# A change to a kernel

A Trainium2 kernel in raw Bass. Each change is traced through the code before it is run; then its result is given, and at the end why.

## The inputs

From the reference program:

~~~python
D_MODEL = 1024
BATCH = 1
SEQ = 128
DEPTH = 2
DEC_BATCH = 1
DEC_SEQ = 512
PAST_LEN = 128
GRID_W = 64
MIX_WIDTH = D_MODEL
CONV_CH = D_MODEL // 4
HYENA_CH = D_MODEL // 4
FOURIER_CH = D_MODEL // 4
HEAD_DIM = 64
N_Q_HEADS = (D_MODEL // 4) // HEAD_DIM
N_KV_HEADS = N_Q_HEADS // 2
Q_PER_KV = N_Q_HEADS // N_KV_HEADS
ATT_CH = N_Q_HEADS * HEAD_DIM
IN_COLS = 2 * CONV_CH + 3 * HYENA_CH + FOURIER_CH + (N_Q_HEADS + 2 * N_KV_HEADS) * HEAD_DIM
CONV_WIDTH = 31
SHORT_WIDTH = 3
HYENA_ORDER = 2
HYENA_EMB = 33
HYENA_FFN = 64
HYENA_DECAY_TARGET = 1e-2
HYENA_FAST_PCT = 0.3
HYENA_SLOW_PCT = 1.5
HYENA_SHIFT = 0.05
WINDOW = 128
ATT_BLOCK = 128
ROPE_BASE = 10000.0
N_GROUPS = 4
EXPERTS_PER_GROUP = 8
N_EXPERTS = N_GROUPS * EXPERTS_PER_GROUP
TOP_K = 2
D_EXPERT = 256
MOE_BLOCK = 256
N_MOD = 6
EPS = 1e-6
NEG_INF = -1e30
kernel_name = "hybrid_prefix_diffusion_trunk_step"
~~~

The reference program's inputs, by name, type and shape:

~~~text
x_prompt: float32 [1, 128, 1024]
x_sample: float32 [1, 512, 1024]
cache_k: float32 [1, 2, 128, 2, 64]
cache_v: float32 [1, 2, 128, 2, 64]
c: float32 [1, 1024]
c_ctx: float32 [1024]
ada_w: float32 [2, 1024, 6144]
ada_b: float32 [2, 6144]
norm1_g: float32 [2, 1024]
norm2_g: float32 [2, 1024]
w_in: float32 [2, 1024, 2048]
conv_dw_w: float32 [2, 31, 256]
conv_dw_b: float32 [2, 256]
conv_ln_g: float32 [2, 256]
conv_ln_b: float32 [2, 256]
hy_short_w: float32 [2, 3, 768]
hy_short_b: float32 [2, 768]
hy_fw1: float32 [2, 33, 64]
hy_fb1: float32 [2, 64]
hy_freq1: float32 [2, 64]
hy_fw2: float32 [2, 64, 64]
hy_fb2: float32 [2, 64]
hy_freq2: float32 [2, 64]
hy_fw3: float32 [2, 64, 1024]
hy_fb3: float32 [2, 1024]
hy_d: float32 [2, 2, 256]
attn_sink: float32 [2, 4]
w_out: float32 [2, 1024, 1024]
router_coarse_w: float32 [2, 1024, 4]
router_coarse_b: float32 [2, 4]
router_fine_w: float32 [2, 1024, 32]
router_fine_b: float32 [2, 32]
exp_gate: float32 [2, 32, 1024, 256]
exp_up: float32 [2, 32, 1024, 256]
exp_down: float32 [2, 32, 256, 1024]
norm_f_g: float32 [1024]
~~~

## The kernel

This version passes the check below. Parts that the changes do not touch are left out, as marked.

~~~python
import numpy as np
import concourse.bass as bass
from concourse import mybir
from contextlib import ExitStack
F32 = mybir.dt.float32
I32 = mybir.dt.int32
U32 = mybir.dt.uint32
ALU = mybir.AluOpType
ACT = mybir.ActivationFunctionType
AX = mybir.AxisListType
P = 128
D = 1024
# ... lines 13 to 15 left out
NT = T // P
DEPTH = 2
# ... lines 18 to 24 left out
NG, EPG, NE, FE = 4, 8, 32, 256
TOPK = 2
SLOTS = 2
# ... lines 28 to 30 left out
BR = 64
HALF = D // 2
NTHR = -(-T // BR)
NOVER = (T * TOPK - 1) // BR
NBLK = -(-(NE + NOVER) // SLOTS) * SLOTS
NSTAT = NE - 2 * SLOTS
# ... lines 37 to 89 left out
def trunk(nc, io, out):
    ctx = ExitStack()
    with ctx:
        def sem(name):
            return ctx.enter_context(nc.semaphore(name))
        def sb(name, shape, dt=F32):
            return ctx.enter_context(nc.sbuf_tensor(name, shape, dt))
        def at(base, off, *dims):
            n = int(np.prod(dims))
            v = base[:, off:off + n]
            if len(dims) == 1:
                return v
            names = "abcde"[:len(dims)]
            return v.rearrange("p (" + " ".join(names) + ") -> p " + " ".join(names),
                               **{x: d for x, d in zip(names[1:], dims[1:])})
        X = sb("X", [P, NT, D])
# ... lines 106 to 146 left out
        wgt_ = sb("wgt", [P, 2, NT])
        wgt = [wgt_[:, q, :] for q in range(2)]
        work = sb("work", [P, 8192])
        hflat = hT[:, :, :].rearrange("p k t -> p (k t)")
        yflat = yT[:, :, :].rearrange("p k t -> p (k t)")
# ... lines 152 to 179 left out
        feo = at(yflat, 0, 2, 2, 2, CH)
        fA = at(yflat, 2560, 2, 2, T)
        fm = at(yflat, 0, 2, T)
# ... lines 183 to 189 left out
        evod = [at(b, 2560, NT, 2, CH) for b in (yflat, hflat)]
        knew = at(yflat, 0, 2, NT, CH)
# ... lines 192 to 195 left out
        adarow = at(work, 7168, HALF)
        nbrow = [at(work, 5760 + l * P, P)[0:8 * KC, :] for l in range(DEPTH)]
        xn = [at(work, 2048, D), at(work, 6144, D)]
# ... lines 199 to 205 stand in the diff
        sg = at(work, 6144, SLOTS, FE)
        hid = at(work, 6656, SLOTS, FE)
        he = at(work, 7168, SLOTS, 2, BR)
        ycomb = [at(work, 2 * D * t, TOPK, D) for t in range(NT - 1)] + [at(yflat, 0, TOPK, D)]
        nfb = at(hflat, 2 * UNIT, D)
# ... lines 211 to 214 left out
        R = [0]
        def rt(*dims):
            o = R[0]
            R[0] += int(np.prod(dims))
            return at(yflat, o, *dims)
        ohs = at(work, 6144, 2 * NT, P)
        lg = at(work, 7680, NT, 36)
        ebt = at(work, 2 * D, NE, NE)
        R[0] = 0
# ... lines 224 to 232 left out
        gexp = kept(NT, NG)
# ... lines 234 to 239 left out
        before = kept(NT + 1, NE)
        assert R[0] <= 1120, R
        R[0] = 0
        gsum = rt(NT)
        ediff = rt(NT)
        emx = rt(NT)
        eden = rt(NT)
        ohr = rt(2 * NT, NE)
        over = rt(NE)
        cum = rt(NE)
        exc = rt(NE)
        thr = rt(NTHR)
        selr = rt(2, NT)
        sele = rt(2, NT)
        flo = rt(2, NT)
# ... lines 255 to 260 stand in the diff
        assert R[0] <= 3072, R
        ebi = sb("ebi", [P, NBLK], I32)
# ... lines 263 to 268 stand in the diff
        G_dram = nc.dram_tensor("g_scratch", (DEPTH, 2, 2, 2, HALF), F32, kind="Internal").ap()
        H_dram = nc.dram_tensor("h_scratch", (T, D), F32, kind="Internal").ap()
        K_dram = nc.dram_tensor("k_scratch", (2 * DEPTH, P, 2 * NT * CH), F32, kind="Internal").ap()
        Y_dram = nc.dram_tensor("y_scratch", (T * TOPK, D), F32, kind="Internal").ap()
# ... lines 273 to 290 left out
        dchain = sem("dchain")
# ... lines 292 to 358 left out
        gate_out = sem("gate_out")
        gate_in = sem("gate_in")
        wo_mm = sem("wo_mm")
        x_mid = sem("x_mid")
        hs_mm = sem("hs_mm")
        hs_ev = sem("hs_ev")
# ... lines 365 to 367 left out
        ro_exp = sem("ro_exp")
# ... lines 369 to 371 left out
        ro_tab = sem("ro_tab")
        ro_1h = sem("ro_1h")
# ... lines 374 to 379 stand in the diff
        xt_mm = sem("xt_mm")
        xe_ok = sem("xe_ok")
# ... lines 382 to 386 left out
        y_mm = sem("y_mm")
        ye_ok = sem("ye_ok")
# ... lines 389 to 391 left out
        d_yout = [sem(f"d_yout{s}") for s in range(SLOTS)]
        d_ic = sem("d_ic")
        d_xt = sem("d_xt")
        d_xe = sem("d_xe")
        d_g = sem("d_g")
        d_sg = sem("d_sg")
        d_hm = sem("d_hm")
        d_ht = sem("d_ht")
        d_he = sem("d_he")
        d_y = sem("d_y")
        d_ye = sem("d_ye")
        nop = sem("nop")
        over_range = range(d_wg[0].num, nop.num + 1)
        assert len(over_range) == 19, "the semaphores of the overflow loop lie in one range"
# ... lines 406 to 412 stand in the diff
        y_fin = sem("y_fin")
        per_layer = {s.num: n for s, n in (
# ... lines 415 to 421 left out
            (at_t, 20), (at_te, 20), (at_pv, 5), (at_o, 20), (yd_ok, 5),
            (hy_lay, 3), (hy_phase, 2), (hy_sine, 2), (hy_f, 10), (hy_raw, 10), (hy_abs, 10), (hy_eo, 10), (hy_norm, 2),
# ... lines 424 to 436 stand in the diff
        def wbuf(j, *dims):
            return at(ring[:, j % 4, :], 0, *dims)
        def w_count(l, j):
            return 16 * (2 + 3 * l + j // 4) + 16 * ((j % 4 == 3) * l + (j == OUT_U + 3)) + l * 32 * uses(0, gu_units, j % 4, NSTAT)
# ... lines 441 to 453 left out
        def dn_count(l, n):
            q = dn_slot(l, n)
            earlier = 16 * l * uses(0, dn_units, q, NSTAT) if q < SLOTS else 16 * apos.count(4)
# ... lines 457 to 476 left out
        def filter_parameters(eng, l):
            for dst, src in (
# ... lines 479 to 487 left out
                eng.dma_start(dst, src).then_inc(fpar_in, 16)
        @block.sync
        def _(sp):
# ... lines 491 to 512 left out
            def out_unit(l, j):
# ... lines 514 to 517 left out
                if j == 3:
                    w = io["w_out"][l][3 * CH:4 * CH, :].rearrange("(g r d) n -> g d r n", g=2, r=2)
                    for g in range(2):
                        sp.dma_start(wbuf(OUT_U + j, 2, D)[g * HD:(g + 1) * HD], w[g]).then_inc(w_full[j % 4], 16)
                    return
                w = io["w_out"][l].rearrange("(i p) n -> p i n", p=P)
                sp.dma_start(wbuf(OUT_U + j, 2, D), w[:, 2 * j:2 * j + 2, :]).then_inc(w_full[j % 4], 16)
# ... lines 525 to 531 left out
                    sp.dma_start(qkrot[32 * b:32 * b + 32, :, :], qkraw[32 * (b ^ 1):32 * (b ^ 1) + 32, :, 0:LS]).then_inc(at_rot, 16)
            def gates_out(l):
                sp.wait_ge(mods_ok, nth(l, mods_ok, 8))
# ... lines 535 to 542 stand in the diff
            sp.dma_start(X[:, 0:4, :], io["x_sample"][0].rearrange("(t p) d -> p t d", p=P)).then_inc(x_in, 16)
            sp.dma_start(X[:, 4, :], io["x_prompt"][0]).then_inc(x_in, 16)
            for dst, name in ((win, "win"), (fwd_s, "fwd_s"), (fwd_p, "fwd_p")):
                table(dst, name, win_in)
            for p in range(8):
                ada_piece(p)
            for l in range(DEPTH):
                if l == 0:
                    in_unit(l, 0)
                    in_unit(l, 1)
                    for dst, name in ((mix_p, "mix_p"), (mix_c, "mix_c"), (mix_s, "mix_s")):
                        table(dst, name, tab_in)
# ... lines 555 to 559 left out
                if l == 0:
                    for dst, name in ((rope, "rope"), (inv_p, "inv_p"), (iota, "iota")):
                        table(dst, name, tab_in)
# ... lines 563 to 589 left out
                if l == 0:
                    for p in range(27, 33):
# ... lines 592 to 598 stand in the diff
                        ada_piece(p)
                def gate_up_in(n, e, done):
# ... lines 601 to 605 left out
                def gate_up_next(n):
                    gate_up_in(n, l * NE + n, gu_sem(l, n) if n < NSTAT else d_wg[n % SLOTS])
                def down_next(n):
                    down_in(n, l * NE + n, dn_sem(l, n) if n < NSTAT else d_wd[n % SLOTS])
# ... lines 610 to 617 left out
                sp.wait_ge(wo_mm, nth(l, wo_mm, 10))
                gate_up_next(0)
                down_next(0)
# ... lines 621 to 627 stand in the diff
                for n in range(NSTAT + SLOTS - ahead_d):
                    if n + ahead_d == NSTAT and l > 0:
                        sp.wait_ge(over_clear, l)
                    if n + ahead_g < NSTAT + SLOTS:
                        sp.wait_ge(g_mm, nth(l, g_mm, n + 1))
                        gate_up_next(n + ahead_g)
                    sp.wait_ge(y_mm, nth(l, y_mm, n + 1))
                    down_next(n + ahead_d)
                sp.wait_ge(ro_tab, l + 1)
                turns = sp.value_load(nturn[0:1, 0:1], min_val=SLOTS, max_val=(NBLK - NSTAT) // SLOTS)
                with sp.Fori(1, turns) as j:
                    for s in range(SLOTS):
                        e = sp.value_load(ebi[0:1, bass.ds(j * SLOTS + (s + NSTAT), 1)], min_val=0, max_val=NE - 1)
                        sp.wait_ge(d_g, j * SLOTS + (s - 1))
                        gate_up_in(NSTAT + s, l * NE + e, d_wg[s])
                        sp.wait_ge(d_y, j * SLOTS + (s - 1))
# ... lines 644 to 650 stand in the diff
                    sp.wait_ge(d_yout[s], turns * 16 + 16)
                yrow = Y_dram.rearrange("(t p k) d -> t p (k d)", p=P, k=TOPK)
                for t in range(NT):
                    sp.dma_start(ycomb[t].rearrange("p k d -> p (k d)"), yrow[t]).then_inc(yc_in[t], 16)
                if l + 1 < DEPTH:
                    in_unit(l + 1, 0)
                    in_unit(l + 1, 1)
                if l + 1 < DEPTH:
                    sp.wait_ge(over_done, 4 * (l + 1))
                    sp.sem_clear(over_range)
                    sp.sem_inc(over_clear)
            for t in range(NT):
                sp.wait_ge(y_fin, t + 1)
                dst = out["y_sample"][0, t * P:(t + 1) * P, :] if t < 4 else out["y_prompt"][0]
                sp.dma_start(dst, X[:, t, :]).then_inc(out_st, 16)
# ... lines 666 to 668 left out
        def _(pool):
            def parameters(l):
                for dst, src in (
# ... lines 672 to 683 left out
                    pool.dma_start(dst, src).then_inc(par_in, 16)
# ... lines 685 to 708 left out
            for l in range(DEPTH):
                for r0, name in ((0, "ada_b"), (6 * KC, "norm1_g"), (7 * KC, "norm2_g")):
                    src = io[name][l].rearrange("(r p) -> r p", p=P)
                    pool.dma_start(nbrow[l][r0:r0 + src.shape[0], :], src).then_inc(cond_in, 16)
# ... lines 713 to 729 left out
            for l in range(DEPTH):
# ... lines 731 to 762 left out
                for n in range(NSTAT):
# ... lines 764 to 769 left out
                    pool.wait_ge(ye_ok, nth(l, ye_ok, n + 1))
# ... lines 771 to 776 left out
                turns = pool.value_load(nturn[0:1, 0:1], min_val=SLOTS, max_val=(NBLK - NSTAT) // SLOTS)
                with pool.Fori(0, turns) as j:
                    for s in range(SLOTS):
                        pool.wait_ge(d_xg[s], j * 16 + 16)
                        pool.sem_inc(nop)
                        pool.wait_ge(d_yout[s], j * 16 + 16)
                        pool.sem_inc(nop)
                        pool.tensor_copy(icol[:, s, 0:1], tabs[:, 0, bass.ds(j * SLOTS + (SLOTS + s + NSTAT), 1)])
                        pool.tensor_copy(icol[:, s, 1:2], tabs[:, 1, bass.ds(j * SLOTS + (s + NSTAT), 1)]).then_inc(d_ic, 1)
                        pool.wait_ge(d_ic, j * SLOTS + (s + 1))
                        pool.sem_inc(nop)
                        pool.wait_ge(d_xt, j * SLOTS + (s + 1))
                        pool.sem_inc(nop)
                        gather_rows(s, icol[:, s, 0:1], d_xg[s])
                        pool.wait_ge(d_ye, j * SLOTS + (s + 2))
                        pool.sem_inc(nop)
                        scatter_rows(s, icol[:, s, 1:2], d_yout[s])
                for s in range(SLOTS):
                    pool.wait_ge(d_xg[s], turns * 16 + 16)
                    pool.sem_inc(nop)
                    pool.wait_ge(d_yout[s], turns * 16 + 16)
                    pool.sem_inc(nop)
                if l + 1 < DEPTH:
                    pool.dma_reset(over_range)
                    pool.sem_inc(over_done)
# ... lines 802 to 804 left out
        def _(pe):
# ... lines 806 to 883 left out
            def columns_of_x(l, n, t, banks):
# ... lines 885 to 887 left out
                for q in range(2):
                    for i in range(4):
                        k, dst = 4 * q + i, ps[:, banks[q], i * P:(i + 1) * P]
# ... lines 891 to 920 left out
            for l in range(DEPTH):
# ... lines 922 to 1143 left out
                def rows_of_h(t):
                    for q in range(2):
                        for i in range(4):
                            last = tr(ps[:, 2 + q, i * P:(i + 1) * P], hT[:, 4 * q + i, t * P:(t + 1) * P], ident)
                        last.then_inc(hs_mm, 1)
# ... lines 1149 to 1151 left out
                for t in range(NT):
                    for h in range(2):
                        n = 2 * t + h
                        if n >= 4:
                            pe.wait_ge(x_mid, nth(l, x_mid, 2 * (n - 4) + 1))
                        for k in range(KC):
                            last = mm(ps[:, (4, 6, 7, 0)[n % 4], :], yT[:, k, t * P:(t + 1) * P],
                                      wo[k // 2][:, k % 2, h * HALF:(h + 1) * HALF], start=(k == 0), stop=(k == KC - 1))
                            if k == KC - 1:
                                last.then_inc(wo_mm, 1)
# ... lines 1162 to 1171 left out
                        if h == 0 and t >= 1:
                            if t >= 2:
                                pe.wait_ge(hs_ev, nth(l, hs_ev, 2 * (t - 1)))
# ... lines 1175 to 1182 left out
                pe.wait_ge(hs_ev, nth(l, hs_ev, 2 * (NT - 1)))
                rows_of_h(NT - 1)
                pe.wait_ge(ro_oh, l + 1)
                pe.wait_ge(x_mid, nth(l, x_mid, 20))
# ... lines 1187 to 1189 left out
                pe.wait_ge(hs_ev, nth(l, hs_ev, 10))
                for n in range(2 * NT):
                    if n % NT == 0:
# ... lines 1193 to 1198 stand in the diff
                        last = tr(ps[:, 0, k * P:(k + 1) * P], xg[:, s, k * P:(k + 1) * P], ident)
                    return last
                def gate_up(s, n):
                    w = [units[i].rearrange("p (k f) -> p k f", k=KC) for i in gu_units[l][gu_slot(l, n)]]
                    for k in range(KC):
                        h, kb = k // 4, k % 4
                        for q in range(2):
                            last = mm(ps[BR * q:BR * q + BR, 1, 0:FE], xe[:, s, kb, BR * h:BR * h + BR], w[q][:, k, :],
                                      start=(k == 0), stop=(k == KC - 1))
                    return last
                def hidden_in(s):
                    for k in range(2):
                        last = tr(ps[:, 2, k * BR:(k + 1) * BR], hid[BR:P, s, k:FE:2], ident[BR:P, BR:P])
                    return last
                def down(s, n):
                    wd = units[dn_units[l][dn_slot(l, n)]].rearrange("p (k d) -> p k d", k=2)
                    for k in range(2):
                        for h in range(2):
                            last = mm(ps[BR * h:BR * h + BR, 3, :], he[:, s, k, :], wd[:, k, HALF * h:HALF * h + HALF],
# ... lines 1218 to 1221 left out
                for n in range(NSTAT):
# ... lines 1223 to 1252 left out
                    if n or l:
                        pe.wait_ge(ye_ok, nth(l, ye_ok, n))
                    down(s, n).then_inc(y_mm, 1)
                pe.wait_ge(ye_ok, nth(l, ye_ok, NSTAT))
                if l > 0:
                    pe.wait_ge(over_clear, l)
                turns = pe.value_load(nturn[0:1, 0:1], min_val=SLOTS, max_val=(NBLK - NSTAT) // SLOTS)
                pe.wait_ge(d_xg[0], 16)
                rows_in(0).then_inc(d_xt, 1)
                with pe.Fori(0, turns) as j:
                    for s in range(SLOTS):
                        i = j * SLOTS + (s + 1)
                        pe.wait_ge(d_xe, i)
                        pe.wait_ge(d_wg[s], j * 32 + 32)
                        gate_up(s, NSTAT + s).then_inc(d_g, 1)
# ... lines 1268 to 1273 left out
                        pe.sem_inc(nop)
# ... lines 1275 to 1277 left out
                        pe.wait_ge(d_ye, i)
                        down(s, NSTAT + s).then_inc(d_y, 1)
                pe.wait_ge(d_ye, turns * SLOTS + 1)
                if l + 1 < DEPTH:
                    pe.sem_inc(over_done)
# ... lines 1283 to 1291 left out
        def _(act):
            A = nc.scalar.activation
            def scaled_rows(l, n, t):
                act.wait_ge(st_dg, norm_event(l, n, t) + 1)
                rows = ycomb[t][:, 1, :] if l and n == 0 else xn[t % 2]
                A(rows, X[:, t, :], ACT.Copy, scale=stat[:, 2, n, t:t + 1]).then_inc(xn_ok, 1)
            def statistics(l, n, t, out_):
                e = norm_event(l, n, t)
                A(out_, X[:, t, :], ACT.Square, accum_out=stat[:, 0, n, t:t + 1]).then_inc(st_sq, 1)
                act.wait_ge(st_sq, e + 1)
                A(stat[:, 1, n, t:t + 1], stat[:, 0, n, t:t + 1], ACT.Sqrt, bias=epsc[:, :], scale=1.0 / D).then_inc(st_rt, 1)
            def modulate(l, n, t, bank):
# ... lines 1304 to 1306 left out
                for i in range(4):
                    last = A(hT[:, i, t * P:(t + 1) * P], ps[:, bank, i * P:(i + 1) * P], ACT.Identity,
                             scale=gain[:, l, n, i, g:g + 1], bias=mods[:, l, 2 * n, i, g:g + 1])
                last.then_inc(h_act, 1)
            def ada_rows(l, b):
                act.wait_ge(a_used, 24 * l + 8 * b + 8)
                r0, r1 = ((0, P), (64, P), (0, 64))[b]
                A(adarow[r0:r1, :], ps[r0:r1, 5, :], ACT.Copy).then_inc(row_ev, 1)
# ... lines 1315 to 1323 left out
            def filter_even(l, o, f):
# ... lines 1325 to 1328 left out
                A(ek[l][:, f, :, :], ps[:, FB, :].rearrange("p (q c) -> p q c", q=2), ACT.Copy).then_inc(hy_es, 1)
            def filter_store(l, o):
# ... lines 1331 to 1334 left out
                A(knew[:, :, 4, :], ps[:, FB, :].rearrange("p (q c) -> p q c", q=2), ACT.Copy).then_inc(hy_ke, 1)
# ... lines 1336 to 1346 left out
            def raw_rows(t):
                act.wait_ge(n_mm, 2 * t + 1)
                A(hT[:, 0:4, t * P:(t + 1) * P], ps[:, (0, 2)[t % 2], :].rearrange("p (k t) -> p k t", k=4), ACT.Copy).then_inc(h_act, 1)
# ... lines 1350 to 1378 left out
            for l in range(DEPTH):
# ... lines 1380 to 1396 left out
                for t in range(NT):
                    act.wait_ge(fo_x, nth(l, fo_x, t + 1))
                    A(fX[:, t, :], ps[:, t, 0:CH], ACT.Copy).then_inc(fo_xe, 1)
# ... lines 1400 to 1419 left out
                A(kraw[:, 0:LS], ps[:, 4, :], ACT.Copy).then_inc(at_ev, 1)
                A(kraw[:, LS:T], ps[:, 2, P:2 * P], ACT.Copy).then_inc(at_ev, 1)
                act.wait_ge(at_mm, nth(l, at_mm, 4))
                A(vtok[:, 0:4, :], ps[:, 6, :].rearrange("p (t c) -> p t c", t=4), ACT.Copy).then_inc(at_ev, 1)
                act.wait_ge(at_mm, nth(l, at_mm, 5))
                A(vtok[:, 4, :], ps[:, 7, P:2 * P], ACT.Copy)
                A(kvo[:, :, :], ps[:, 7, 0:256].rearrange("p (q c) -> p q c", q=2), ACT.Copy).then_inc(at_ev, 1)
                for c in range(2):
                    act.wait_ge(fo_b, nth(l, fo_b, c + 1))
                    A(fm[:, c, 0:LS], ps[:, 3 + c, :], ACT.Copy)
                    A(fm[:, c, LS:T], ps[:, 5 + c, 0:LP], ACT.Copy).then_inc(fo_be, 1)
# ... lines 1431 to 1437 left out
                for m in range(6):
                    last = A(u[m][:, LS:T], ps[:, (3, 6)[m // 4], m % 4 * P:(m % 4 + 1) * P], ACT.Identity,
                             scale=tap(m, 1), bias=tap(m, 3))
# ... lines 1441 to 1456 left out
                def middle_tap(m):
                    act.wait_ge(hy_u, nth(l, hy_u, m + 2))
                    A(u[m][:, 0:LS], ps[:, 7, :], ACT.Identity, scale=tap(m, 1), bias=tap(m, 3)).then_inc(hy_u1, 1)
# ... lines 1460 to 1463 left out
                for i in range(NT):
                    nk = (3, 4, 4, 3, 1)[i]
                    for h in range(4):
# ... lines 1467 to 1469 left out
                        A(probT[:, h, 0:nk * P], ps[:, 4 + h % 2, 0:nk * P], ACT.Copy).then_inc(at_te, 1)
# ... lines 1471 to 1476 left out
                for o in range(2):
                    for c in range(2):
                        act.wait_ge(hy_zt, nth(l, hy_zt, 2 * o + c + 1))
                        A(zs[:, 0:4, c * P:(c + 1) * P], ps[:, c, :].rearrange("p (t c) -> p t c", t=4), ACT.Copy)
                        A(zs[:, 4, c * P:(c + 1) * P], ps[:, 2 + c, 0:P], ACT.Copy).then_inc(hy_z, 1)
                    for f in range(2):
                        act.wait_ge(hy_fz, nth(l, hy_fz, 3 * o + 2 + f))
                        A(ez[:, f, :, :], ps[:, 2 * f, :].rearrange("p (q c) -> p q c", q=2), ACT.Copy).then_inc(hy_ez, 1)
# ... lines 1485 to 1487 left out
                def store_rows(t):
                    for q in range(2):
                        act.wait_ge(hs_mm, nth(l, hs_mm, 2 * t + q + 1))
                        if q == 0 and (l or t >= 2):
                            act.wait_ge(hs_st[t % 2], nth(l, hs_st[t % 2], 16 * (t // 2)))
                        A(htok[:, t % 2, :].rearrange("p (b k a) -> p k a b", b=KC, k=KC)[:, 4 * q:4 * q + 4, :, :],
                          ps[:, 2 + q, :].rearrange("p (k a b) -> p k a b", k=4, b=KC), ACT.Copy).then_inc(hs_ev, 1)
                    act.wait_ge(hs_ev, nth(l, hs_ev, 2 * t + 2))
                    act.dma_start(H_dram[t * P:(t + 1) * P, :], htok[:, t % 2, :]).then_inc(hs_st[t % 2], 16)
                for t in range(NT):
                    act.wait_ge(x_mid, nth(l, x_mid, 4 * t + 4))
# ... lines 1499 to 1511 left out
                A(gexp[:, :, :], gt[:, :, :], ACT.Exp).then_inc(ro_exp, 1)
                act.wait_ge(ro_sub, nth(l, ro_sub, 2))
                A(emx[:, :], ediff[:, :], ACT.Exp).then_inc(ro_exp, 1)
# ... lines 1515 to 1520 left out
                def rows_out(s):
                    return A(xe[:, s, :, :], ps[:, 0, :].rearrange("p (k t) -> p k t", k=4), ACT.Copy)
                act.wait_ge(xt_mm, nth(l, xt_mm, 1))
                rows_out(0).then_inc(xe_ok, 1)
                for n in range(NSTAT):
                    s = n % SLOTS
                    act.wait_ge(g_mm, nth(l, g_mm, n + 1))
                    A(sg[BR:P, s, :], ps[0:BR, 1, 0:FE], ACT.Silu).then_inc(sg_ok, 1)
# ... lines 1529 to 1538 stand in the diff
                        elif n == 5:
                            filter_sine(l + 1, 1)
                        elif 6 <= n < 6 + NT:
# ... lines 1542 to 1548 left out
                        elif n in (20, 21):
                            filter_even(l + 1, 1, n - 20)
                        elif n == 22:
# ... lines 1552 to 1558 stand in the diff
                with act.Fori(0, turns) as j:
                    for s in range(SLOTS):
                        act.wait_ge(d_g, j * SLOTS + (s + 1))
# ... lines 1562 to 1582 stand in the diff
                        modulate(l + 1, 0, t - 2, (4, 6)[t % 2])
                    if t < NT:
                        act.wait_ge(x_new, nth(l, x_new, t + 1))
                        statistics(l + 1, 0, t, ycomb[t][:, 1, :])
        @block.vector
        def _(dve):
            V = nc.vector
            chain = [0]
            def step(ins):
                chain[0] += 1
                ins.then_inc(dchain, 1)
                dve.wait_ge(dchain, chain[0])
            def bc(ap, n):
                return ap.rearrange("p (a b) -> p a b", b=1).to_broadcast([P, ap.shape[1], n])
            def row(ap, n):
                return ap.rearrange("p (b a) -> p b a", b=1).to_broadcast([P, n, ap.shape[1]])
            def root(l, n, t):
                e = norm_event(l, n, t)
                dve.wait_ge(st_rt, e + 1)
                return V.reciprocal(stat[:, 2, n, t:t + 1], stat[:, 1, n, t:t + 1])
# ... lines 1603 to 1610 left out
            def add_bias(l, slot_, part, src):
                V.tensor_tensor(mods[:, l, slot_, :, :], src, bc(nb[:, l, part, :], 2), ALU.add).then_inc(mods_ok, 1)
            def norm_gain(l, n, ready):
                dve.wait_ge(mods_ok, nth(l, mods_ok, ready))
                V.scalar_tensor_tensor(out=gain[:, l, n, :, :], in0=mods[:, l, 2 * n + 1, :, :], scalar=1.0,
                                       in1=bc(nb[:, l, 6 + n, :], 2), op0=ALU.add, op1=ALU.mult).then_inc(mods_ok, 1)
            def conditioning(l, b):
# ... lines 1618 to 1623 left out
                if b == 0:
                    src = ps[:, (4, 2)[l], :].rearrange("p (q j r) -> p j q r", q=4, j=4)
                    for part in range(2):
                        add_bias(l, part, part, src[:, 2 * part:2 * part + 2, :, 0:2])
                else:
                    src = ps[:, 5, 0:256].rearrange("p (q j r) -> p j q r", q=4, j=2)
# ... lines 1630 to 1673 left out
            def filter_norm(l, o):
                dve.wait_ge(hy_norm, 2 * l + o + 1)
                step(V.tensor_scalar(rnorm[:, o, :], ps[:, FB + 1, 0:4], EPS, None, ALU.add))
                V.reciprocal(rnorm[:, o, :], rnorm[:, o, :]).then_inc(hy_rn, 1)
# ... lines 1678 to 1708 left out
            for l in range(DEPTH):
# ... lines 1710 to 1851 left out
                def residual(t, h):
# ... lines 1853 to 1855 left out
                    dve.wait_ge(wo_mm, nth(l, wo_mm, n + 1))
                    V.tensor_tensor(rtmp[:, h, :], ps[:, (4, 6, 7, 0)[n % 4], :], g1b[:, g, cols], ALU.mult).then_inc(x_mid, 1)
                    dve.wait_ge(x_mid, nth(l, x_mid, 2 * n + 1))
                    V.tensor_tensor(X[:, t, cols], X[:, t, cols], rtmp[:, h, :], ALU.add).then_inc(x_mid, 1)
                def choose(a, b):
# ... lines 1861 to 1876 left out
                    for g in range(NG):
                        last = V.tensor_tensor(lfm[:, a:b, g * EPG:(g + 1) * EPG], lf[:, :, g * EPG:(g + 1) * EPG],
                                               goh[:, a:b, g:g + 1].to_broadcast([P, n, EPG]), ALU.add)
                    step(last)
                    for q in range(2):
                        step(V.tensor_reduce(top[q][:, a:b], m_, AX.X, ALU.max))
                        step(V.tensor_tensor(l_, m_, bc(top[q][:, a:b], NE), ALU.is_lt))
                        step(V.scalar_tensor_tensor(out=l_, in0=l_, scalar=1000.0, in1=ids, op0=ALU.mult, op1=ALU.add))
                        step(V.tensor_reduce(tidx[:, q, a:b], l_, AX.X, ALU.min))
                        step(V.tensor_tensor(oh[:, q, a:b, :], ids, bc(tidx[:, q, a:b], NE), ALU.is_equal))
# ... lines 1887 to 1898 left out
                dve.wait_ge(gate_in, nth(l, gate_in, 16))
# ... lines 1900 to 1912 left out
                    root(l, 1, t).then_inc(st_dg, 1)
                modulate(l, 1, NT - 1, 0)
# ... lines 1915 to 1920 stand in the diff
                ohf = oh.rearrange("p q t e -> p q (t e)")
                ohe = oh.rearrange("p q t e -> p (q t) e")
                step(V.tensor_scalar(extra, ps[:, 4, NT * NE:(NT + 1) * NE], -1.0, 0.0, ALU.add, ALU.max))
                V.tensor_tensor(ohr.rearrange("p (q t) e -> p q (t e)", q=2), ohf, row(rank, 2), ALU.mult)
                step(V.tensor_scalar(extra, extra, BR.bit_length() - 1, None, ALU.arith_shift_right))
                V.tensor_copy(over[:, :], extra)
                step(V.tensor_reduce(selr.rearrange("p a b -> p (a b)"), ohr, AX.X, ALU.add))
# ... lines 1928 to 1932 left out
                step(V.tensor_reduce(sele.rearrange("p a b -> p (a b)"), ohr, AX.X, ALU.add))
# ... lines 1934 to 1939 left out
                step(V.tensor_tensor(ft, bc(sr, NTHR - 1), row(thr[:, 1:NTHR], 2 * NT), ALU.is_ge))
                step(V.tensor_reduce(fl, ft, AX.X, ALU.add))
                V.scalar_tensor_tensor(out=sr, in0=fl, scalar=-float(BR), in1=sr, op0=ALU.mult, op1=ALU.add)
# ... lines 1943 to 1946 left out
                step(V.tensor_tensor(ohb[:, :, :], row(iota[:, 0:NBLK + SLOTS], 2 * NT), bc(bk, NBLK + SLOTS), ALU.is_equal))
                V.tensor_tensor(ohb[:, :, :], ohb[:, :, :], bc(iota[:, P:P + 2 * NT], NBLK + SLOTS), ALU.mult)
# ... lines 1949 to 1954 stand in the diff
                V.tensor_copy(ebi[:, 0:NE], iota[:, 0:NE])
                V.tensor_scalar(ebi[:, NE:NBLK], ebf[:, :], float(NE - 1), None, ALU.min)
                step(V.tensor_scalar(nturn[:, 1:2], cum[:, NE - 1:NE], float(NE - NSTAT + 1), None, ALU.add))
# ... lines 1958 to 1960 left out
                slots = ps[:, 7, 0:NBLK + SLOTS]
                step(V.tensor_scalar(tabz[:, :], slots, 0.0, 8192.0, ALU.is_equal, ALU.mult))
                step(V.scalar_tensor_tensor(out=tabf[:, :], in0=slots, scalar=-1.0, in1=tabz[:, :], op0=ALU.add, op1=ALU.add))
                step(V.tensor_copy(tabi[:, 1, :], tabf[:, :]))
                step(V.tensor_scalar(tabi[:, 0, :], tabi[:, 1, :], 1, 1, ALU.arith_shift_right, ALU.logical_shift_left))
# ... lines 1966 to 1983 stand in the diff
                        elif n == 4:
                            filter_sine(l + 1, 1)
# ... lines 1986 to 1998 left out
                            filter_norm(l + 1, 1)
                        elif n == 24:
# ... lines 2001 to 2030 stand in the diff
                    elif 1 <= t <= NT:
                        i = t - 1
                        if i == 0:
                            dve.wait_ge(tab_in, 160)
# ... lines 2035 to 2042 stand in the diff
          "exp_down norm_f_g").split()
OUTPUTS = {"y_prompt": (1, LP, D), "y_sample": (1, LS, D), "state_k": (1, DEPTH, LP, 2, HD),
           "state_v": (1, DEPTH, LP, 2, HD)}
def program(nc, arrays):
    io = {}
    for name, a in arrays.items():
        io[name] = nc.dram_tensor("in_" + name, a.shape, mybir.dt.from_np(a.dtype), kind="ExternalInput").ap()
# ... lines 2050 to 2060 left out
~~~

## The check

Each version is built for the chip and then run in the instruction-level simulator with its race detector on. The run must end, and the outputs must be finite and agree with the reference within bounds. A version can fail by a data race, a semaphore race, a deadlock, NaN or inf, wrong values, a read of memory that it has not written, or a refusal by the build. The simulator fills memory that was never written with NaN and refuses most reads of bytes that still belong to an earlier tile.

## Change 1, to the kernel above

~~~diff
--- before.py
+++ after.py
@@ -199,7 +199,8 @@
         g1b = at(work, 0, 2, D)
         rtmp = at(work, 3072, 2, HALF)
         htok = at(work, 4096, 2, D)
-        g2b = at(yflat, 3072, 2, D)
+        g2h = at(yflat, 3072, 2, HALF)
+        geff = at(yflat, 4096, SLOTS, HALF)
         xg = at(work, 0, SLOTS, HALF)
         xe = at(work, 1024, SLOTS, 4, 2 * BR)
         ye = at(work, 2048, SLOTS, HALF)
@@ -255,6 +256,7 @@
         flt = rt(2, NT, NTHR - 1)
         ohb = rt(2 * NT, NBLK + SLOTS)
         blk = rt(2, NT)
+        ohw = rt(2 * NT, NBLK + SLOTS)
         ebf = rt(NBLK - NE)
         tabf = rt(NBLK + SLOTS)
         tabz = rt(NBLK + SLOTS)
@@ -263,6 +265,8 @@
         nturn = sb("nturn", [P, 2], I32)
         tabs = sb("tabs", [P, 2, NBLK + SLOTS], I32)
         tabi = sb("tabi", [P, 2, NBLK + SLOTS], I32)
+        wsl = sb("wsl", [P, 2, NBLK + SLOTS])
+        wcol = sb("wcol", [P, SLOTS, 2])
         halfi = sb("halfi", [P, 1], I32)
         icol = sb("icol", [P, SLOTS, 2], I32)
         ps = ctx.enter_context(nc.psum_tensor("ps", [P, 8, 512], F32))
@@ -374,6 +378,7 @@
         ro_tm = sem("ro_tm")
         ro_tok = sem("ro_tok")
         ro_w = sem("ro_w")
+        ro_wm = sem("ro_wm")
         wd_full = [sem(f"wd_full{s}") for s in range(SLOTS)]
         xg_in = [sem(f"xg_in{s}") for s in range(SLOTS)]
         y_out = [sem(f"y_out{s}") for s in range(SLOTS)]
@@ -406,7 +411,6 @@
         over_done = sem("over_done")
         over_clear = sem("over_clear")
         yc_in = [sem(f"yc_in{t}") for t in range(NT)]
-        yc_first = sem("yc_first")
         yc_sum = sem("yc_sum")
         x_new = sem("x_new")
         out_st = sem("out_st")
@@ -424,13 +428,13 @@
             (hy_rn, 2), (hy_k, 6), (hy_es, 4), (hy_kd, 4), (hy_ke, 2), (hy_sum, 14), (k_out, 32), (k_in, 32),
             (hy_u, 7), (hy_u1, 7), (hy_uc, 7), (hy_zt, 4), (hy_z, 4), (hy_dz, 4), (hy_fz, 6), (hy_ez, 4),
             (hy_y, 6), (hy_inv, 4), (hy_zn, 4),
-            (gate_out, 64), (gate_in, 32), (wo_mm, 10), (x_mid, 20), (hs_mm, 10), (hs_ev, 10),
+            (gate_out, 64), (gate_in, 48), (wo_mm, 10), (x_mid, 20), (hs_mm, 10), (hs_ev, 10),
             (hs_st[0], 48), (hs_st[1], 32), (ro_mm, 5), (ro_lg, 2), (ro_sub, 2), (ro_exp, 2), (ro_oh, 1), (ro_rank, 1), (ro_tab, 1),
             (ro_1h, 2), (ro_tm, 1), (ro_tok, 1), (ro_w, 1),
             (xg_in[0], 8 * NSTAT), (xg_in[1], 8 * NSTAT), (y_out[0], 8 * NSTAT - 16), (y_out[1], 8 * NSTAT - 16),
             (xt_mm, NSTAT), (xe_ok, NSTAT), (g_mm, NSTAT), (sg_ok, NSTAT), (hm_ok, NSTAT), (ht_mm, NSTAT),
             (he_ok, NSTAT), (y_mm, NSTAT), (ye_ok, NSTAT),
-            *((s, 16) for s in yc_in), (yc_first, 5), (yc_sum, 10), (x_new, 5))}
+            *((s, 16) for s in yc_in), (ro_wm, 1), (yc_sum, 5), (x_new, 5))}
         def nth(l, s, n):
             return per_layer[s.num] * l + n
         CONV_U, FOUR_U, ATT_U, HY_U, OUT_U = 0, 2, 3, 5, 8
@@ -535,8 +539,8 @@
                 for r in range(2):
                     for g in range(2):
                         sp.dma_start(G_dram[l, r, g], grow[64 * r + g:64 * r + 64:32, l, :]).then_inc(gate_out, 16)
-            def gate_rows(l, r, dst):
-                src = G_dram[l, r].rearrange("(a g) h c -> a (g h c)", a=1).to_broadcast([P, 2 * D])
+            def gate_rows(l, dst):
+                src = G_dram[l, 0].rearrange("(a g) h c -> a (g h c)", a=1).to_broadcast([P, 2 * D])
                 sp.dma_start(dst.rearrange("p g d -> p (g d)"), src).then_inc(gate_in, 16)
             table(feat, "feat", const_in)
             table(sq, "sq", const_in)
@@ -592,7 +596,7 @@
                         ada_piece(p)
                 sp.wait_ge(hy_y, nth(l, hy_y, 6))
                 sp.wait_ge(gate_out, nth(l, gate_out, 64))
-                gate_rows(l, 0, g1b)
+                gate_rows(l, g1b)
                 if l == 0:
                     sp.wait_ge(hy_zn, nth(l, hy_zn, 4))
                     for p in range(33, 48):
@@ -621,7 +625,9 @@
                 sp.wait_ge(a_used, 24 * DEPTH)
                 gate_up_next(1)
                 down_next(1)
-                gate_rows(l, 1, g2b)
+                for h in range(2):
+                    src = G_dram[l, 1:2, :, h, :].to_broadcast([BR, 2, HALF])
+                    sp.dma_start(g2h[BR * h:BR * h + BR, :, :], src).then_inc(gate_in, 16)
                 if l:
                     sp.wait_ge(hs_mm, nth(l, hs_mm, 10))
                     gate_up_next(3)
@@ -644,7 +650,6 @@
                         down_in(NSTAT + s, l * NE + e, d_wd[s])
                 if l + 1 == DEPTH:
                     sp.dma_start(nfb, io["norm_f_g"].rearrange("(a d) -> a d", a=1).to_broadcast([P, D])).then_inc(tab_in, 16)
-                sp.wait_ge(ro_w, l + 1)
                 sp.wait_ge(k_out, 16 * 2 * DEPTH)
                 for s in range(SLOTS):
                     sp.wait_ge(y_out[s], nth(l + 1, y_out[s], 0))
@@ -1193,6 +1198,15 @@
                         pe.wait_ge(ro_1h, nth(l, ro_1h, n // NT + 1))
                     last = mm(ps[:, 7, 0:NBLK + SLOTS], ohs[:, n, :], ohb[:, n, :], start=(n == 0), stop=(n == 2 * NT - 1))
                 last.then_inc(ro_tm, 1)
+                pe.wait_ge(ro_w, l + 1)
+                for q in range(2):
+                    for t in range(NT - 1):
+                        mm(ps[:, 5, 0:NBLK + SLOTS], ohs[:, q * NT + t, :], ohw[:, q * NT + t, :],
+                           start=(q + t == 0), stop=(q * NT + t == 2 * NT - 2))
+                for q in range(2):
+                    last = mm(ps[:, 5, P:P + NBLK + SLOTS], ohs[:, q * NT + NT - 1, :], ohw[:, q * NT + NT - 1, :],
+                              start=(q == 0), stop=(q == 1))
+                last.then_inc(ro_wm, 1)
                 pe.wait_ge(ro_tok, l + 1)
                 def rows_in(s):
                     for k in range(4):
@@ -1529,10 +1543,6 @@
                     if n + 1 < NSTAT:
                         act.wait_ge(xt_mm, nth(l, xt_mm, n + 2))
                         rows_out(1 - s).then_inc(xe_ok, 1)
-                    act.wait_ge(y_mm, nth(l, y_mm, n + 1))
-                    if n >= SLOTS:
-                        act.wait_ge(y_out[s], nth(l, y_out[s], 16 * (n // SLOTS)))
-                    A(ye[:, s, :], ps[:, 3, :], ACT.Copy).then_inc(ye_ok, 1)
                     if l + 1 < DEPTH:
                         if n == 3:
                             filter_sine(l + 1, 0)
@@ -1552,7 +1562,6 @@
                             filter_store(l + 1, 1)
                 if l > 0:
                     act.wait_ge(over_clear, l)
-                act.sem_inc(d_ye)
                 turns = act.value_load(nturn[0:1, 0:1], min_val=SLOTS, max_val=(NBLK - NSTAT) // SLOTS)
                 act.wait_ge(d_xt, 1)
                 rows_out(0).then_inc(d_xe, 1)
@@ -1562,21 +1571,10 @@
                         A(sg[BR:P, s, :], ps[0:BR, 1, 0:FE], ACT.Silu).then_inc(d_sg, 1)
                         act.wait_ge(d_xt, j * SLOTS + (s + 2))
                         rows_out(1 - s).then_inc(d_xe, 1)
-                        act.wait_ge(d_y, j * SLOTS + (s + 1))
-                        act.wait_ge(d_yout[s], j * 16 + 16)
-                        A(ye[:, s, :], ps[:, 3, :], ACT.Copy).then_inc(d_ye, 1)
                 if l + 1 < DEPTH:
                     act.sem_inc(over_done)
                 A(stat[:, 1, 0, 0:1], epsc[:, :], ACT.Sqrt)
-                act.wait_ge(ro_w, l + 1)
-                def weigh(t):
-                    act.wait_ge(yc_in[t], nth(l, yc_in[t], 16))
-                    A(ycomb[t][:, 0, :], ycomb[t][:, 0, :], ACT.Copy, scale=wgt[0][:, t:t + 1]).then_inc(yc_first, 1)
-                weigh(0)
-                weigh(1)
                 for t in range(NT + 2):
-                    if t + 2 < NT:
-                        weigh(t + 2)
                     if l + 1 < DEPTH and 1 <= t <= NT:
                         scaled_rows(l + 1, 0, t - 1)
                     if l + 1 < DEPTH and t >= 2:
@@ -1915,6 +1913,12 @@
                 choose(EARLY, NT)
                 V.tensor_tensor(ediff[:, :], top[1][:, :], top[0][:, :], ALU.subtract).then_inc(ro_sub, 1)
                 V.tensor_scalar(thr[:, :], iota[:, 0:NTHR], float(BR), None, ALU.mult)
+                dve.wait_ge(ro_exp, nth(l, ro_exp, 1))
+                step(V.tensor_reduce(gsum[:, :], gexp[:, :, :], AX.X, ALU.add))
+                dve.wait_ge(ro_exp, nth(l, ro_exp, 2))
+                step(V.scalar_tensor_tensor(out=eden[:, :], in0=emx[:, :], scalar=1.0, in1=gsum[:, :], op0=ALU.add, op1=ALU.mult))
+                step(V.reciprocal(wgt[0][:, :], eden[:, :]))
+                step(V.tensor_tensor(wgt[1][:, :], wgt[0][:, :], emx[:, :], ALU.mult))
                 dve.wait_ge(ro_rank, l + 1)
                 rank = ps[:, 4, 0:NT * NE]
                 extra = tabi[:, 0, 0:NE]
@@ -1949,6 +1953,10 @@
                 for q in range(2):
                     V.tensor_tensor(ohs[:, q * NT:(q + 1) * NT, :], row(iota[:, 0:P], NT), bc(sr[:, q * NT:(q + 1) * NT], P),
                                     ALU.is_equal).then_inc(ro_1h, 1)
+                dve.wait_ge(ro_1h, nth(l, ro_1h, 2))
+                V.scalar_tensor_tensor(out=ohw[:, :, :], in0=ohb[:, :, :], scalar=0.0,
+                                       in1=bc(wgt_[:, :, :].rearrange("p q t -> p (q t)"), NBLK + SLOTS),
+                                       op0=ALU.is_gt, op1=ALU.mult).then_inc(ro_w, 1)
                 eover = ebt[:, 0:NBLK - NE, :]
                 step(V.tensor_tensor(eover, row(cum[:, :], NBLK - NE), bc(iota[:, 0:NBLK - NE], NE), ALU.is_le))
                 step(V.tensor_reduce(ebf[:, :], eover, AX.X, ALU.add))
@@ -1966,18 +1974,24 @@
                 step(V.tensor_scalar(tabi[:, 1, :], tabi[:, 1, :], 1, None, ALU.logical_shift_left))
                 V.tensor_tensor(tabs[:, :, :], tabi[:, :, :], halfi[:, 0:1].rearrange("p (a b) -> p a b", b=1)
                                 .to_broadcast([P, 2, NBLK + SLOTS]), ALU.bitwise_or).then_inc(ro_tok, 1)
-                dve.wait_ge(ro_exp, nth(l, ro_exp, 1))
-                step(V.tensor_reduce(gsum[:, :], gexp[:, :, :], AX.X, ALU.add))
-                dve.wait_ge(ro_exp, nth(l, ro_exp, 2))
-                step(V.scalar_tensor_tensor(out=eden[:, :], in0=emx[:, :], scalar=1.0, in1=gsum[:, :], op0=ALU.add, op1=ALU.mult))
-                step(V.reciprocal(wgt[0][:, :], eden[:, :]))
-                V.tensor_tensor(wgt[1][:, :], wgt[0][:, :], emx[:, :], ALU.mult).then_inc(ro_w, 1)
+                dve.wait_ge(ro_wm, l + 1)
+                step(V.tensor_copy(wsl[:, :, :], ps[:, 5, 0:2 * P].rearrange("p (g n) -> p g n", g=2)[:, :, 0:NBLK + SLOTS]))
+                dve.wait_ge(gate_in, nth(l, gate_in, 48))
+                def slot_gates(s, columns):
+                    step(V.tensor_scalar(geff[:, s, :], g2h[:, 1, :], columns[:, 1:2], None, ALU.mult))
+                    step(V.scalar_tensor_tensor(out=geff[:, s, :], in0=g2h[:, 0, :], scalar=columns[:, 0:1], in1=geff[:, s, :],
+                                                op0=ALU.mult, op1=ALU.add))
                 for n in range(NSTAT):
                     s = n % SLOTS
+                    slot_gates(s, wsl[:, :, n])
                     dve.wait_ge(sg_ok, nth(l, sg_ok, n + 1))
                     V.tensor_tensor(hid[BR:P, s, :], sg[BR:P, s, :], ps[BR:P, 1, 0:FE], ALU.mult).then_inc(hm_ok, 1)
                     dve.wait_ge(ht_mm, nth(l, ht_mm, n + 1))
                     V.tensor_copy(he[:, s, :, :].rearrange("p k t -> p (k t)"), ps[:, 2, 0:2 * BR]).then_inc(he_ok, 1)
+                    dve.wait_ge(y_mm, nth(l, y_mm, n + 1))
+                    if n >= SLOTS:
+                        dve.wait_ge(y_out[s], nth(l, y_out[s], 16 * (n // SLOTS)))
+                    V.tensor_tensor(ye[:, s, :], ps[:, 3, :], geff[:, s, :], ALU.mult).then_inc(ye_ok, 1)
                     if l + 1 < DEPTH:
                         if n == 2:
                             filter_sine(l + 1, 0)
@@ -2001,30 +2015,31 @@
                             small_parameters(l + 1)
                 if l > 0:
                     dve.wait_ge(over_clear, l)
+                dve.sem_inc(d_ye)
                 turns = dve.value_load(nturn[0:1, 0:1], min_val=SLOTS, max_val=(NBLK - NSTAT) // SLOTS)
                 with dve.Fori(0, turns) as j:
                     for s in range(SLOTS):
                         i = j * SLOTS + (s + 1)
+                        step(V.tensor_copy(wcol[:, s, :], wsl[:, :, bass.ds(j * SLOTS + (s + NSTAT), 1)]))
+                        slot_gates(s, wcol[:, s, :])
                         dve.wait_ge(d_sg, i)
                         V.tensor_tensor(hid[BR:P, s, :], sg[BR:P, s, :], ps[BR:P, 1, 0:FE], ALU.mult).then_inc(d_hm, 1)
                         dve.wait_ge(d_ht, i)
                         V.tensor_copy(he[:, s, :, :].rearrange("p k t -> p (k t)"), ps[:, 2, 0:2 * BR]).then_inc(d_he, 1)
+                        dve.wait_ge(d_y, i)
+                        dve.wait_ge(d_yout[s], j * 16 + 16)
+                        V.tensor_tensor(ye[:, s, :], ps[:, 3, :], geff[:, s, :], ALU.mult).then_inc(d_ye, 1)
                 if l + 1 < DEPTH:
                     dve.sem_inc(over_done)
-                dve.wait_ge(gate_in, nth(l, gate_in, 32))
                 for t in range(NT + 2):
                     if t < NT:
-                        dve.wait_ge(yc_first, nth(l, yc_first, t + 1))
-                        V.scalar_tensor_tensor(out=ycomb[t][:, 0, :], in0=ycomb[t][:, 1, :], scalar=wgt[1][:, t:t + 1],
-                                               in1=ycomb[t][:, 0, :], op0=ALU.mult, op1=ALU.add).then_inc(yc_sum, 1)
+                        dve.wait_ge(yc_in[t], nth(l, yc_in[t], 16))
+                        V.tensor_tensor(X[:, t, :], X[:, t, :], ycomb[t][:, 0, :], ALU.add).then_inc(yc_sum, 1)
                     if 1 <= t <= NT:
                         if l + 1 < DEPTH:
                             root(l + 1, 0, t - 1).then_inc(st_dg, 1)
                         else:
                             step(root(DEPTH, 0, t - 1))
-                    if t < NT:
-                        dve.wait_ge(yc_sum, nth(l, yc_sum, 2 * t + 1))
-                        V.tensor_tensor(ycomb[t][:, 0, :], ycomb[t][:, 0, :], g2b[:, t // 4, :], ALU.mult).then_inc(yc_sum, 1)
                     if l + 1 < DEPTH:
                         if t >= 2:
                             modulate(l + 1, 0, t - 2, (5, 7)[t % 2])
@@ -2035,8 +2050,8 @@
                         V.scalar_tensor_tensor(out=X[:, i, :], in0=X[:, i, :], scalar=stat[:, 2, 0, i:i + 1], in1=nfb,
                                                op0=ALU.mult, op1=ALU.mult).then_inc(y_fin, 1)
                     if t < NT:
-                        dve.wait_ge(yc_sum, nth(l, yc_sum, 2 * t + 2))
-                        V.tensor_tensor(X[:, t, :], X[:, t, :], ycomb[t][:, 0, :], ALU.add).then_inc(x_new, 1)
+                        dve.wait_ge(yc_sum, nth(l, yc_sum, t + 1))
+                        V.tensor_tensor(X[:, t, :], X[:, t, :], ycomb[t][:, 1, :], ALU.add).then_inc(x_new, 1)
 INPUTS = ("x_prompt x_sample cache_k cache_v c c_ctx ada_w ada_b norm1_g norm2_g w_in conv_dw_w conv_dw_b "
           "conv_ln_g conv_ln_b hy_short_w hy_short_b hy_fw1 hy_fb1 hy_freq1 hy_fw2 hy_fb2 hy_freq2 hy_fw3 hy_fb3 "
           "hy_d attn_sink w_out router_coarse_w router_coarse_b router_fine_w router_fine_b exp_gate exp_up "
~~~

### Trace

**Step 1. Hunks in order.**
- Layout: `g2b` becomes `g2h` (yflat 3072 to 4096) and `geff` (yflat 4096 to 5120).
- `ohw` joins the `rt` area. `wsl`, `wcol` are new SBUF tensors and `ro_wm` a new semaphore. `yc_first` goes.
- Counts: `gate_in` 32 to 48, `ro_wm` 1, `yc_sum` 10 to 5.
- SP: `gate_rows` serves only `g1b`. Two DMAs fill `g2h`. `sp.wait_ge(ro_w, l + 1)` before the `ycomb` loads goes.
- PE: two more groups into bank 5, columns 0 and P, from `ohs` and `ohw`.
- ACT: loses the `ye` copy in both loops, `act.sem_inc(d_ye)` and `weigh`.
- DVE: computes `wgt` earlier, makes `ohw`, `wsl`, `geff`; takes over `ye`, the first `d_ye` increment, and adds both `ycomb` rows to X directly.

**Step 2. Space and extents.** NOVER = 1279 // 64 = 19, so NBLK = 52 and NBLK + SLOTS = 54. The `rt` run is 20 + 320 + 96 + 10 + 30 + 90 = 566, then `ohb` 540, `blk` 10, `ohw` 540, `ebf` 20, and 108 for the tables: 1784. `assert R[0] <= 3072, R` holds and nothing reaches `g2h`. yflat has 8 × 640 = 5120 columns, so `geff` ends exactly at its end.

**Step 3. Gate rows.** `G_dram[l, 1:2, :, h, :]` is (1, 2, 512), broadcast to 64 partitions. Partitions 64h to 64h+63 hold column half h, which is how `down` places its output at `ps[BR * h:BR * h + BR, 3, :]`. `gate_in` gains 16 + 32 = 48 per layer, and DVE waits for `nth(l, gate_in, 48)` before the first `slot_gates`. The DMA comes after SP's `wo_mm` wait for 10, so yT has been read. Closed.

**Step 4. Bank 5 groups.** The first group runs 8 matmuls into columns 0 to 53, with start at q + t = 0 and stop at q·5 + t = 8 (q = 1, t = 3). The second group starts only after the first is finished, at columns 128 to 181. Its start clears bits of the bank, but the Trainium skill's PSUM page says that data is kept, and the first group adds no more. The DVE copy takes `[:, :, 0:54]` of two 128-column parts, all written. Group 0 holds tiles 0 to 3 and group 1 tile 4, matching `g2h[:, 0, :]` for samples and `g2h[:, 1, :]` for the prompt.

**Step 5. `ohw` operands.** `wgt` is finished through `step` calls. `ohb` is multiplied before the two `ohs` writes, and DVE waits for `ro_1h` 2 before reading. The test `is_gt` 0 needs token ids above zero; the later `slots == 0` test for an empty slot and the `-1.0` shift agree with that. `ohb` is not changed, so the concurrent PE read of it only shares a read. PE waits for `ro_w`; DVE then waits for `ro_wm`. PE needs nothing from DVE between these, so no cycle arises.

**Step 6. `ye` on DVE, static loop.** For n = 0, DVE makes `geff[:, 0, :]`, then `hid`, `he`, waits for `y_mm` 1, writes `ye[:, 0, :]`. For n = 2 it waits for `y_out[0]` 16, the scatter of n = 0. At n = 27 it waits for `y_out[1]` 16 × 13. PE waits for `ye_ok` n before `down(n)`, so bank 3 has been read. The operands are one PSUM and one SBUF tensor, which is legal. `geff` is rewritten two trips later, after DVE's `y_mm` wait in the trip between, and PE's `down` there has waited for `ye_ok`.

**Step 7. Dynamic loop.** `dve.sem_inc(d_ye)` makes 1, so PE's first `wait_ge(d_ye, 1)` passes, and Pool's wait for j·2 + s + 2 = 2 means the first `ye`. With turns = 2 the last is 5, and PE's tail waits for 2·2 + 1 = 5. `wcol` is copied from `wsl` at index j·2 + s + 28, under `step`. Counts agree.

**Step 8. What left with ACT's `ye` copy?** In the old program ACT ran, per slot, Silu, then `rows_out(1 - s).then_inc(d_xe, 1)`, then the `ye` copy with `d_ye`. Each `d_ye` therefore stood behind that slot's `rows_out` on one strict FIFO queue. Who else now orders the last `rows_out`?

Take turns = 2, j = 1, s = 1. ACT waits for `d_xt` 5 and runs `rows_out(0)`, the lookahead with no user, taking `d_xe` to 5. It writes `xe[:, 0]`: work 1024 to 1536. PE's loop waits for `d_xe, i` with i at most 4, so 5 is not waited for there.

**Step 9. Follow the other side.** SP waits for `y_out` and `d_yout[s]` at turns·16 + 16, then loads `ycomb[0]`, which is `at(work, 0, 2, 1024)`: work 0 to 2048. This covers xe slot 0 (1024 to 1536). The chain behind `d_yout` is: Pool's scatter after `d_ye` 5; DVE's `ye` after `d_y` 4, `d_ht` 4, `d_sg` 4; PE's `down` after its own `rows_in`. On ACT only the Silu (`d_sg` 4) lies on that chain, and it precedes `rows_out(0)`. Pool's gather waits are on `d_xt`, a PE event that precedes `rows_out`.

**Step 10. Could another wait close it?** SP's printed lines between the loop and the loads are the `nfb` load, the `k_out`, `y_out` and `d_yout` waits. SP's `over_done` wait, which would include ACT's `act.sem_inc(over_done)`, stands after the loads, and in the last layer does not exist. PE's lines 1268 to 1273 and 1275 to 1277 are left out. A wait there for `d_xe` i + 1 before `down` would order it; the printed `pe.wait_ge(d_xe, i)` at the head of each trip serves the next `gate_up`, so no such wait is needed by that code. The removed `weigh(0)` read `ycomb` only after the load and never ordered it.

So an ACT write of xe and a DMA write of the same bytes are unordered.

**Step 11. Remaining places.** `xg`'s last read, by `rows_in`, precedes `down` on PE, so `d_y` covers it. `sg`, `hid` and `he` are read before `d_ye`. `ycomb[4]` lies over `ohw` and the tables, which are read before `wsl` exists and thus before any `ye`. In the tail `yc_sum` counts 5 and `x_new` 5, and X's second addition waits for the first. Values match the old formula, as weight times gate is folded into the rows.

**Step 12. Weighing.** Arithmetic, counts and bounds all hold. The one fault is the lost order between ACT's last `rows_out(0)` and SP's load of `ycomb[0]`. In time the ACT copy would end well before the load, so values would likely be right, but a race detector that goes by ordering should report it, in layer 0 already. The left-out PE lines are the only thing that could still close it. The forecast is a data race.

Verdict before the run: it fails with a data race (chance of passing: 23 in 100).

### Result

The version failed with a data race.

~~~text
RaceCondition: Single-core race (core 0)
READ(wcol) without proper synchronization with prior op WRITE(wcol) which is DVE instruction #717, but this READ is only synchronized with DVE instructions through #715.
Prior Instruction I-8566 : DVE TensorCopy out=[dt.float32@wcol_set:[[4, 128], [1, 2]]] in=[dt.float32@wsl_set:R[DVE_tmp_8573][[108, 128], [54, 2]]]  update:S[dchain]++1
Current Instruction I-8576 : DVE TensorScalarPtr wait:S[dchain]>=243 out=[dt.float32@yT_set+4096:[[5120, 128], [1, 512]]] in=[dt.float32@yT_set+3584:[[5120, 128], [1, 512]], dt.float32@wcol_set+1:[[4, 128], [1, 1]]] op0=AluOpType.mult reverse0=False op1=AluOpType.bypass reverse1=False apply_transpose=False is_tensor_scalar_addr=False is_scalar_tensor_tensor=False is_tensor_tensor_scan=False negate_second_output=False  update:S[dchain]++1
~~~

## Trying a fix

The message names a DVE write of `wcol` (#717) and a multiply into `geff[:, 0, :]` whose wait, `dchain` >= 243, proves DVE only through #715. The change calls `step` inside `dve.Fori`. `chain[0]` advances when the code is built, so each wait is a constant, while each turn adds six increments. Turn 0 leaves 248, so in turn 1 the wait for 243 passes before the new copy is counted. Later `step` calls, in layer 1, also wait too low. The loop needs a count that grows with `j`: a semaphore in `over_range`, cleared between layers. All three loop steps per slot share the slip. Separately, steps 8 to 10 found ACT's last `rows_out(0)` unordered before `ycomb[0]`; SP must wait for `d_xe`.

~~~diff
--- before.py
+++ after.py
@@ -406,7 +406,8 @@
         d_y = sem("d_y")
         d_ye = sem("d_ye")
+        d_gs = sem("d_gs")
         nop = sem("nop")
         over_range = range(d_wg[0].num, nop.num + 1)
-        assert len(over_range) == 19, "the semaphores of the overflow loop lie in one range"
+        assert len(over_range) == 20, "the semaphores of the overflow loop lie in one range"
         over_done = sem("over_done")
         over_clear = sem("over_clear")
@@ -655,4 +656,5 @@
                     sp.wait_ge(y_out[s], nth(l + 1, y_out[s], 0))
                     sp.wait_ge(d_yout[s], turns * 16 + 16)
+                sp.wait_ge(d_xe, turns * SLOTS + 1)
                 yrow = Y_dram.rearrange("(t p k) d -> t p (k d)", p=P, k=TOPK)
                 for t in range(NT):
@@ -1978,7 +1980,7 @@
                 step(V.tensor_copy(wsl[:, :, :], ps[:, 5, 0:2 * P].rearrange("p (g n) -> p g n", g=2)[:, :, 0:NBLK + SLOTS]))
                 dve.wait_ge(gate_in, nth(l, gate_in, 48))
-                def slot_gates(s, columns):
-                    step(V.tensor_scalar(geff[:, s, :], g2h[:, 1, :], columns[:, 1:2], None, ALU.mult))
-                    step(V.scalar_tensor_tensor(out=geff[:, s, :], in0=g2h[:, 0, :], scalar=columns[:, 0:1], in1=geff[:, s, :],
+                def slot_gates(s, columns, done=step):
+                    done(V.tensor_scalar(geff[:, s, :], g2h[:, 1, :], columns[:, 1:2], None, ALU.mult))
+                    done(V.scalar_tensor_tensor(out=geff[:, s, :], in0=g2h[:, 0, :], scalar=columns[:, 0:1], in1=geff[:, s, :],
                                                 op0=ALU.mult, op1=ALU.add))
                 for n in range(NSTAT):
@@ -2021,6 +2023,11 @@
                     for s in range(SLOTS):
                         i = j * SLOTS + (s + 1)
-                        step(V.tensor_copy(wcol[:, s, :], wsl[:, :, bass.ds(j * SLOTS + (s + NSTAT), 1)]))
-                        slot_gates(s, wcol[:, s, :])
+                        part = [3 * s]
+                        def turn_step(ins):
+                            part[0] += 1
+                            ins.then_inc(d_gs, 1)
+                            dve.wait_ge(d_gs, j * (3 * SLOTS) + part[0])
+                        turn_step(V.tensor_copy(wcol[:, s, :], wsl[:, :, bass.ds(j * SLOTS + (s + NSTAT), 1)]))
+                        slot_gates(s, wcol[:, s, :], turn_step)
                         dve.wait_ge(d_sg, i)
                         V.tensor_tensor(hid[BR:P, s, :], sg[BR:P, s, :], ps[BR:P, 1, 0:FE], ALU.mult).then_inc(d_hm, 1)
~~~

Each turn now waits for 6j + 1 to 6j + 6 on `d_gs`, its own increments, and `dchain` again matches `chain[0]` after the loop. `d_gs` lies between `d_ye` and `nop`, so the range holds 20 and is cleared with the others. `d_xe` ends at 2·turns + 1, which SP awaits before the loads. The remaining risks are a semaphore or DVE register too many, and faults in the tail or layer 1 that the first race hid. Chance of passing: 77 in 100.

The patched version passed the check.

The pass confirms the count that follows `j`; the patch cures the `wcol` fault (not run on a chip). "proves DVE only through #715" is misread: 243 covers DVE only through turn 0's first copy, #705; #715, turn 0's last `he`, is known through `d_y`. "SP must wait for `d_xe`" was not tested alone and rests on left-out PE lines.

## Why change 1 failed

The rule is in the code: a wait value fixed when the loop body is traced cannot count runtime trips. Before the change the printed loop held no `step`, and its waits took their values from `j`.

A chip could read stale weights too: the Trainium skill's VectorE page reports that a `[P,1]` `tensor_reduce` result used as the next op's scalar operand, with no semaphore between, was read stale; that a `tensor_copy` result used so is read stale as well is inferred from this.

The trace in hindsight. The verdict was right, but for a cause that the message does not name. Step 7 decided it wrongly: "under `step`. Counts agree." For the same reason step 5's "`wgt` is finished through `step` calls" can be relied on in layer 0 alone, since the surplus stays in `dchain`. Step 12's "Arithmetic, counts and bounds all hold" and "The one fault is the lost order" fall with it.

The recounted 1784, NBLK = 52, `d_ye` 5 and `d_xe` 5 are right. The second suspected fault, steps 8 to 10, is closed in the patched version by a wait of SP for `d_xe`; whether it would have been reported alone was not run, and step 10 itself leaned on PE lines left out.

To carry over. When a change puts a helper that counts in Python inside a runtime loop, check whether its wait value depends on the loop register; unless the semaphore is reset in each trip, a constant orders the first trip at most and does not guard the accesses of later trips.
